# A change to a kernel

A Trainium2 kernel in raw Bass. Each change is traced through the code before it is run; then its result is given, and at the end why.

## The inputs

From the reference program:

~~~python
D_MODEL = 1024
BATCH = 1
SEQ = 512
DEPTH = 2
N_MIXERS = 3
N_A = len(range(0, DEPTH, N_MIXERS))
N_B = len(range(1, DEPTH, N_MIXERS))
N_C = len(range(2, DEPTH, N_MIXERS))
N_SUBLAYERS = 3
N_MOD = 3
CONV_WIDTH = 31
N_HEADS = 16
HEAD_DIM = D_MODEL // N_HEADS
Q_BLOCK = 128
POOL_WINDOWS = (2, 4, 8, 16)
POOL_GROUPS = len(POOL_WINDOWS)
POOL_GROUP_DIM = D_MODEL // POOL_GROUPS
D_FF = ((8 * D_MODEL // 3 + 127) // 128) * 128
EPS = 1e-6
kernel_name = "hybrid_conv_stickbreak_pool_macaron"
_drawn_inputs = setup_inputs
def setup_inputs(seed: int = 0) -> dict:
    key = jax.random.key(seed)
    ks = jax.random.split(key, 26)
    n = lambda k, shape, s: jax.random.normal(k, shape, jnp.float32) * s
    D, F, G = D_MODEL, D_FF, POOL_GROUP_DIM
    return {
        "x": n(ks[0], (BATCH, SEQ, D), 1.0),
        "c": n(ks[1], (BATCH, D), 1.0),
        "cond_w": n(ks[2], (D, D), D ** -0.5),
        "cond_b": n(ks[3], (D,), 0.02),
        "ada_w": n(ks[4], (DEPTH, D, N_SUBLAYERS * N_MOD * D), 0.1 * D ** -0.5),
        "ada_b": n(ks[5], (DEPTH, N_SUBLAYERS * N_MOD * D), 0.02),
        "norm_g": 1.0 + n(ks[6], (DEPTH, N_SUBLAYERS, D), 0.02),
        "ffn_w1": n(ks[7], (DEPTH, 2, D, F), D ** -0.5),
        "ffn_w3": n(ks[8], (DEPTH, 2, D, F), D ** -0.5),
        "ffn_w2": n(ks[9], (DEPTH, 2, F, D), F ** -0.5),
        "a_w_in": n(ks[10], (N_A, D, 2 * D), D ** -0.5),
        "a_b_in": n(ks[11], (N_A, 2 * D), 0.02),
        "a_dw": n(ks[12], (N_A, CONV_WIDTH, D), CONV_WIDTH ** -0.5),
        "a_dw_b": n(ks[13], (N_A, D), 0.02),
        "a_ln_g": 1.0 + n(ks[14], (N_A, D), 0.02),
        "a_ln_b": n(ks[15], (N_A, D), 0.02),
        "a_w_out": n(ks[16], (N_A, D, D), D ** -0.5),
        "a_b_out": n(ks[17], (N_A, D), 0.02),
        "b_w_qkv": n(ks[18], (N_B, D, 3 * D), D ** -0.5),
        "b_q_g": 1.0 + n(ks[19], (N_B, HEAD_DIM), 0.02),
        "b_k_g": 1.0 + n(ks[20], (N_B, HEAD_DIM), 0.02),
        "b_w_o": n(ks[21], (N_B, D, D), D ** -0.5),
        "p_w": n(ks[22], (N_C, POOL_GROUPS, G, G), G ** -0.5),
        "p_b": n(ks[23], (N_C, POOL_GROUPS, G), 0.02),
        "p_scale": 1.0 + n(ks[24], (N_C, D), 0.1),
    }
def setup_inputs(seed=0):
    import zlib
    import numpy as np
    out = dict(_drawn_inputs(seed))
    spreads = {}
    factors = {'cond_b': 8.0,
     'a_b_in': 4.394,
     'a_ln_g': 4.194,
     'a_ln_b': 4.71,
     'a_b_out': 2.816,
     'b_q_g': 8.0,
     'b_k_g': 22.63}
    for name, (base, spread) in spreads.items():
        noise = np.random.default_rng([zlib.crc32(name.encode()), seed]).standard_normal(out[name].shape)
        drawn = base * np.exp(spread * noise) if base else spread * noise
        out[name] = __import__('jax').numpy.asarray(drawn.astype(out[name].dtype))
    for name, factor in factors.items():
        out[name] = (out[name] * factor).astype(out[name].dtype)
    return out
~~~

## The kernel

This version passes the check below. Parts that the changes do not touch are left out, as marked.

~~~python
from contextlib import ExitStack
import numpy as np
import concourse.bass as bass
from concourse import mybir
F32 = mybir.dt.float32
F32R = mybir.dt.float32r
U32 = mybir.dt.uint32
ALU = mybir.AluOpType
ACT = mybir.ActivationFunctionType
P = 128
S = 512
D = 1024
F = 2816
KD = D // P
KF = F // P
HF = KF // 2
W = 31
PB = [5] * 6 + [6] * 2
TV = [W - 4 * b for b in PB]
PB_AT = [4 * sum(PB[:c]) for c in range(KD)]
PBM = max(PB)
PIVOT = 4
LAG = 2
CENTRED = {6: (0, 1, 2, 3, 4), 7: (5,)}
HEADS = 16
HD = D // HEADS
EPS = 1e-6
EXP_LN_SET = 6
NEG = -1.0e30
SIGNLESS = 0x7FFFFFFF
SLAB = KD * 2 * P
DOWN = HF * P
GW = 512
NFFN = 4
PIECE = [slice(512, 1280), slice(0, 512)]
QL = S + (S - P) + P + (S - 2 * P)
N_UP = [0, 50, 88, 142]
N_DOWN = [n + KF for n in N_UP]
N_CONV = N_DOWN[0] + 2 * KD
N_OUT = N_CONV + KD
N_QKV = N_DOWN[2] + 2 * KD
N_WO = N_QKV + 12
assert N_UP[1] == N_OUT + 4 and N_UP[2] == N_DOWN[1] + 2 * KD and N_UP[3] == N_WO + 4
VEC = {}
# ... lines 45 to 49 left out
NVEC = _at
START = [0, 1, 4, 5, 2, 3]
START_AT = [(0, 1), (2, 3), (4, 5), (6, 7), (8, 9), (0, 1)]
START_USE = [1, 1, 1, 1, 1, 2]
STEP0 = 1
Q_FFN = [6, 20, 31]
Q_BODIES = [11, 11, 7, 0]
Q_DOWN = 17
ENTRY = {0: 0, 1: 1, 3: 2, 4: 3, 5: 4, 6: 5}
FIRST = {0: N_UP[0], 1: N_CONV, 3: N_UP[1], 4: N_UP[2], 5: N_QKV, 6: N_UP[3]}
FFN_ENTRY = [0, 3, 4, 6]
FFN_TURN = [ENTRY[m] for m in FFN_ENTRY]
MODS = {0: (0, 0), 1: (0, 1), 3: (0, 2), 4: (1, 0), 5: (1, 1), 6: (1, 2)}
def trunk(nc, x_in, up_in, down_in, mix_in, ada_in, vec_in, dw_in, dwb_in, con_in, ind_in, sel_in, out):
    ctx = ExitStack()
    with ctx:
        def sb(name, shape, dt=F32):
            return ctx.enter_context(nc.sbuf_tensor(name, shape, dt))
        def sem(name):
            return ctx.enter_context(nc.semaphore(name))
        x = sb("x", [P, KD, S])
        with nc.sbuf_tensor("stk0", [P, 6, S], F32R) as stk0:
            pass
        act_tmp = sb("act_tmp", [P, 2, S])
        with nc.sbuf_tensor("sq_tmp", [P, 2, S], F32) as sq_tmp:
            pass
        parts = sb("parts", [P, 2, S], F32R)
        ss = sb("ss", [P, S])
        ada_acc = sb("ada_acc", [P, GW])
        fac_hi, fac_lo = parts[:, 0, :], parts[:, 1, :]
        ident = sb("ident", [P, P])
        ones = sb("ones", [P, P])
        ones_r = sb("ones_r", [P, P], F32R)
        st_r = sb("st_r", [P, 4], F32R)
# ... lines 84 to 91 left out
        st = sb("st", [P, 32])
        eps_col = st[:, 22:23]
# ... lines 94 to 98 left out
        with ExitStack() as scope:
            def ov(name, shape, dt=F32):
                return scope.enter_context(nc.sbuf_tensor(name, shape, dt))
# ... lines 102 to 140 left out
            ov("pad_f", [P, 2 * (KF - KD) * S - 2 * S])
            up_tmp = [ov(f"up_tmp{i}", [P, S])[:, :] for i in range(2)]
        with ExitStack() as scope:
            ov("pad_d", [P, 3 * SLAB])
            sel = ov("sel", [P, KD, P], F32R)
            y = ov("y", [P, 4, S])
            y_hi = ov("y_hi", [P, S], F32R)
            y_lo = ov("y_lo", [P, S], F32R)
            sel_f = ov("sel_f", [P, KD, P])
            con_f = ov("con_f", [P, 4, P])
            ind = ov("ind", [P, KD, 32])
            sq_qk = ov("sq_qk", [P, 2, S])
        stk = [stk0, stk1]
        K_HI, K_LO, Q_HI, Q_LO = range(4)
        ps = ctx.enter_context(nc.psum_tensor("ps", [P, 8, S], F32))
        pair = [[ps[:, 0, :], ps[:, 1, :]], [ps[:, 2, :], ps[:, 3, :]]]
        down_ps = [ps[:, 4, :], ps[:, 5, :]]
        row = ps[:, 6, :]
        ada_ps = ps[:, 7, 0:8]
        ada_rows = ps[:, 7, 0:P].rearrange("p (n r) -> p n r", n=4)
        ada_t = ps[:, 7, P:2 * P]
        mean_row = ps[:, 7, :]
        pivot_row = ps[:, 6, :]
        ln_sq, ln_sum = ps[:, 4, 0:4], ps[:, 0, 0:4]
        pivot_ps = ps[:, 7, 0:4]
        pivot_col, off_sq = st[:, 24:28], st[:, 28:32]
        zps = ps[:, :, :].rearrange("p b s -> p (b s)")
        x_in_s = [sem(f"x_in{i}") for i in range(2)]
        vec_s = sem("vec_in")
        stage_s = [sem(f"stage_in{i}") for i in range(10)]
        raw_s = [sem("raw0_in"), sem("raw1_in")]
        ada_s = sem("ada_in")
        dw_s = sem("dw_in")
        con_s = sem("con_in")
        out_s = sem("out_written")
        ones_done = sem("ones_done")
        hi_done = sem("hi_done")
        lo_done = sem("lo_done")
        slab_done = sem("slab_done")
        half_done = sem("half_done")
        ada_step = sem("ada_step")
        ada_col = sem("ada_col")
        ada_sum = sem("ada_sum")
        mod_done = sem("mod_done")
        e_done = sem("e_done")
        sq_done = sem("sq_done")
        ss_step = sem("ss_step")
        pivot_done = sem("pivot_done")
        pivot_kept = sem("pivot_kept")
        cen_done = sem("cen_done")
        lnsum_done = sem("lnsum_done")
        off_step = sem("off_step")
        stat_done = sem("stat_done")
        vec_step = sem("vec_step")
        sqrt_done = sem("sqrt_done")
        fac_step = sem("fac_step")
        facr_step = sem("facr_step")
        gs_done = sem("gs_done")
        gate_done = sem("gate_done")
        rdiag_done = sem("rdiag_done")
        row_done = sem("row_done")
        t_done = sem("t_done")
        hhi_done = sem("hhi_done")
        hsum_done = sem("hsum_done")
        ehi_done = sem("ehi_done")
        elo_done = sem("elo_done")
        e_used = sem("e_used")
        shift_step = sem("shift_step")
        bias_sum = sem("bias_sum")
        bias_done = sem("bias_done")
        fac_kept = sem("fac_kept")
        u0_done = sem("u0_done")
# ... lines 213 to 263 left out
        def vcol(name, i, n=1):
            return vec[:, VEC[name] + i:VEC[name] + i + n]
        def mod(layer, sub, which, i=0, n=KD):
            at = ((layer * 3 + sub) * 3 + which) * KD + i
            return mods[:, at:at + n]
        def f32(ap):
            return ap.bitcast(F32)
        def z_of(t, p):
            base = 3 * S * (t % 2)
            return zps[:, base + PIECE[p].start:base + PIECE[p].stop]
        def spread_bank(b):
            return down_ps[b % 2] if b < KD or b >= 14 else ps[:, 6 + b % 2, :]
        def restack(queue, c, groups):
            queue.wait_ge(u_done, c + 1)
            if c >= 3:
                queue.wait_ge(tapp_done, c - 2)
            n = S + PB[c] - 1
            for g in groups:
                for j in range(4):
                    at = TV[c] + PB[c] * j
                    queue.dma_start(u_blk[32 * j:32 * j + 32, c % 3, g, 0:n],
                                    u[32 * g:32 * g + 32, c % 2, at:at + n]).then_inc(ublk_s[c % 2], 16)
        def h_parts(m):
            return 4 * m + (4 if m > 2 else 0)
        def h_odd_parts(m):
            return 4 * m - (4 if m > 2 else 0)
        def ss_steps(m):
            return 6 * m + (m > 1) + max(0, m - 3)
        def entry(m):
            return (e_hi, e_lo) if m in (3, 6) else (h_hi, h_lo)
        shift_acc = act_tmp[:, 1, 0:2 * P]
        bias_ps = ps[:, 7, 16:18]
        c_wide, e_wide = (ada_acc[:, 32 * KD * i:32 * KD * (i + 1)].rearrange("p (k r) -> p k r", r=32) for i in range(2))
        def wide(ap):
            return ap.rearrange("p (k r) -> p k r", r=1).broadcast_to((P, KD, 32))
        def bias_steps(m):
            return ENTRY[m] + 1 + (2 if m else 0)
        def qk_square(c):
            return (sq_tmp if c % 4 >= 2 else sq_qk)[:, c % 2, :]
        def t_buf(c):
            return (sq_tmp if c % 4 >= 2 else act_tmp)[:, c % 2, :]
        @block.sync
        def _(sp):
            def load(n, src, cols=SLAB):
                if n >= 2:
                    sp.wait_ge(lo_done, n - 1)
                sp.dma_start(raw[n % 2][:, 0:cols], src).then_inc(raw_s[n % 2], 16)
            def load_ada(a):
                sp.wait_ge(ada_step, 4 * a + (STEP0 - 48))
                sp.dma_start(ada_raw[:, :, :].rearrange("p k n -> p (k n)"), ada_in[a, :, :]).then_inc(ada_s, 16)
            def up_loads(j, i, ada):
                for s in range(2):
                    sp.wait_ge(lo_done, N_UP[j] + 2 * i + s + 1)
                    sp.dma_start(raw[s][:, :], up_in[KF * j + 2 * i + 2 + s, :, :]).then_inc(raw_s[s], 16)
                    if ada:
                        load_ada(2 * (Q_FFN[j] + i) + s)
# ... lines 320 to 339 left out
            sp.dma_start(vec[:, :], vec_in).then_inc(vec_s, 16)
            sp.dma_start(ident[:, :], con_in[:, 0, :]).then_inc(vec_s, 16)
            def load_group(n):
                for s in range(2):
                    b, a = START_AT[n][s], 2 * START[n] + s
                    if START_USE[n] == 2:
                        sp.wait_ge(ada_sum, 1)
                    sp.dma_start(stage[b][:, :, :].rearrange("p k n -> p (k n)"), ada_in[a, :, :]).then_inc(stage_s[b], 16)
# ... lines 348 to 416 left out
        def _(pool):
            pool.memset(eps_col, EPS).then_inc(ones_done, 1)
            pool.memset(ones[:, :], 1.0).then_inc(ones_done, 1)
            def squares(m, c):
                if c == 0:
                    return
                pool.wait_ge(sq_done, KD * m + c + 1)
                if c > 1:
                    pool.wait_ge(ss_step, ss_steps(m) + c - 1)
                a = sq_tmp[:, 0, :] if c == 1 else ss[:, :]
                pool.tensor_tensor(ss[:, :], a, sq_tmp[:, c % 2, :], ALU.add).then_inc(ss_step, 1)
            def h_odds(m):
                for c in range(1, KD, 2):
                    pool.wait_ge(hhi_done, KD * m + c + 1)
                    pool.tensor_tensor(h_lo[:, c, :], t_buf(c), f32(h_hi[:, c, :]), ALU.subtract) \
                        .then_inc(h_odd_done, 1)
# ... lines 433 to 436 left out
            def v_add(c):
                pool.wait_ge(v_done, c + 1)
                if c > 1:
                    pool.wait_ge(vsum_step, c - 1)
                if c == PIVOT:
                    pool.wait_ge(pivot_done, 1)
                a = v[:, 0, :] if c == 1 else v_sum[:, :]
                pool.tensor_tensor(v_sum[:, :], a, v[:, c, :], ALU.add).then_inc(vsum_step, 1)
            pool.wait_ge(eye_done, 4)
            pool.wait_ge(dw_s, 32)
            def tap_matrices(c):
                if c >= 2:
                    pool.wait_ge(tapp_done, c - 1)
                n = 4 * PB[c]
                pool.tensor_tensor(
                    taps_w[:, c % 2, 0:n * 32].rearrange("p (t m) -> p t m", t=n),
                    eye_blk[:, :].rearrange("p (t m) -> p t m", t=1).broadcast_to((P, n, 32)),
                    dw_blk[:, PB_AT[c]:PB_AT[c] + n].rearrange("p (t m) -> p t m", m=1).broadcast_to((P, n, 32)),
                    ALU.mult).then_inc(tapw_done, 1)
            def distance_add(c):
                pool.wait_ge(sq_done, KD * 2 + c + 1)
                if c > 1:
                    pool.wait_ge(ss_step, ss_steps(2) + c - 1)
                a = prod[:, 0, :] if c == 1 else ss[:, :]
                pool.tensor_tensor(ss[:, :], a, prod[:, c, :], ALU.add).then_inc(ss_step, 1)
            tap_matrices(0)
            for c in range(KD):
# ... lines 464 to 478 left out
            def split_low(c):
                for k in range(2):
                    pool.wait_ge(qkhi_done, 2 * c + k + 1)
                    pool.tensor_tensor(parted[:, (K_LO, Q_LO)[k], :], qk[:, (KD + c, c)[k], :],
                                       f32(parted[:, (K_HI, Q_HI)[k], :]), ALU.subtract).then_inc(qklo_done, 1)
# ... lines 484 to 489 left out
        def _(act):
            def hi(n, cols=SLAB):
                act.wait_ge(raw_s[n % 2], 16 * (n // 2 + 1))
                if n >= 2:
                    act.wait_ge(slab_done, n - 1)
                act.activation(wsp[n % 2][:, 0, 0:cols], raw[n % 2][:, 0:cols], ACT.Copy).then_inc(hi_done, 1)
            def square(m, c, src, ready, value):
                act.wait_ge(ready, value)
                if c >= 2:
                    act.wait_ge(ss_step, ss_steps(m) + max(1, c - 2))
                act.activation(sq_tmp[:, c % 2, :], src, ACT.Square).then_inc(sq_done, 1)
            def table():
                act.wait_ge(ones_done, 2)
                act.activation(st[:, 20:21], ones[:, 0:1], ACT.Sqrt)
            def root(m):
                if m == 2:
                    act.wait_ge(vec_step, 4 * m + 1)
                    act.activation(st[:, 4:8], st[:, 0:4], ACT.Sqrt).then_inc(sqrt_done, 1)
                    return
                act.wait_ge(stat_done, m + 1)
                act.activation(st[:, 4:8], row[:, 0:4], ACT.Sqrt, bias=eps_col, scale=1.0 / D) \
                    .then_inc(sqrt_done, 1)
            def entry_high(m, c):
                if c == 0:
                    act.wait_ge(gs_done, (m if m < 2 else m - 1) + 1)
                act.activation(entry(m)[0][:, c, :], x[:, c, :], ACT.Copy, scale=gs[:, c:c + 1]).then_inc(ehi_done, 1)
            def h_his(m, layer, sub):
                for c in range(KD):
                    act.wait_ge(t_done, KD * m + c + 1)
                    if entry(m)[0] is h_hi:
                        if c < KD - 1:
                            act.wait_ge(e_used, (KD - 1) * ENTRY[m] + c + 1)
                        else:
                            act.wait_ge(slab_done, FIRST[m] + 1)
                    shift = mod(layer, sub, 0, c, 1)
                    if c % 2:
                        act.activation(t_buf(c), t_buf(c), ACT.Identity, bias=shift).then_inc(hsum_done, 1)
                        act.wait_ge(hsum_done, h_odd_parts(m) + c // 2 + 1)
                        act.activation(h_hi[:, c, :], t_buf(c), ACT.Copy).then_inc(hhi_done, 1)
                    else:
                        act.activation(h_hi[:, c, :], t_buf(c), ACT.Identity, bias=shift).then_inc(hhi_done, 1)
                    if c == 3:
                        hi(FIRST[m] + 2)
            def up_step(j, i, s, split=True, first=None, turn=None):
                n = N_UP[j] + 2 * i + s
                tmp = act_tmp[:, s, :]
                if first is not None:
                    tmp = up_tmp[0]
                    act.wait_ge(u0_done, 2 * ENTRY[first] + 1)
                    act.wait_ge(bias_done, bias_steps(first))
                    act.activation(tmp, tmp, ACT.Silu, bias=b0[:, 0:1]).then_inc(silu_done, 1)
                else:
                    act.wait_ge(slab_done, n + 1)
# ... lines 543 to 596 left out
            def distance(c):
                act.wait_ge(cen_done, c + 1)
                act.activation(prod[:, c, :], prod[:, c, :], ACT.Square).then_inc(sq_done, 1)
            for c in range(KD):
                if c == 0:
                    act.wait_ge(u0_done, 2 * ENTRY[1] + 1)
                    act.wait_ge(bias_done, bias_steps(1))
                    act.activation(prod[:, 0, :], prod[:, 0, :], ACT.Sigmoid, bias=b0[:, 1:2]).then_inc(sig_done, 1)
                else:
                    act.wait_ge(slab_done, N_CONV + c + 1)
# ... lines 607 to 615 left out
                act.wait_ge(u_done, c + 1)
                act.activation(v_odd[:, :], u[:, c % 2, 1:1 + S], ACT.Copy, scale=dw[:, c, 1:2]).then_inc(tap_one, 1)
                restack(act, c, (2, 3))
                for b in CENTRED.get(c, ()):
# ... lines 620 to 624 left out
            for c in range(KD):
                act.wait_ge(t_done, KD * 2 + c + 1)
                act.activation(t_buf(c), t_buf(c), ACT.Silu, scale=vcol("ln_g", c),
                               bias=vcol("ln_b", c)).then_inc(yact_done, 1)
                act.wait_ge(yact_done, c + 1)
                act.activation(h_hi[:, c, :], t_buf(c), ACT.Copy).then_inc(hhi_done, 1)
            def out_steps(n0, m, nxt):
                for i in range(4):
                    if i < 2:
                        hi(n0 + i + 2)
                    elif i == 2:
                        hi(nxt)
                    for d in (2 * i, 2 * i + 1):
                        square(m, d, x[:, d, :], x_done, KD * (m - 2) + d + 1)
                        entry_high(m, d)
                hi(nxt + 1)
# ... lines 641 to 650 left out
            def y_root(g):
                act.wait_ge(yv_done, g + 1)
                act.activation(y[:, 1, :], y[:, 0, :], ACT.Sqrt).then_inc(ysq_done, 1)
            for s in range(12):
                if 0 < s < 11:
# ... lines 656 to 672 left out
            def o_high(c):
                act.wait_ge(av_done, c + 1)
                act.activation(h_hi[:, c, :], ps[:, 6 + c % 2, :], ACT.Copy).then_inc(ohi_done, 1)
            def weights(t, p):
                act.wait_ge(cum_done, 2 * t + p + 1)
                if t >= 4 and p == 0:
                    act.wait_ge(av_done, t // 2 - 1)
                act.activation(a_f[:, t % 4, PIECE[p]], z_of(t, p), ACT.Exp).then_inc(a_done, 1)
            act.add_instruction(mybir.InstLoadActFuncSet(
                name=nc.get_next_instruction_name(), engine=mybir.EngineType.Activation, act_func_set_id=EXP_LN_SET))
            for t in range(HEADS):
                if t == 0:
                    act.wait_ge(bc_done, 2 * KD)
                for p in range(2):
# ... lines 687 to 693 left out
                    else:
                        act.wait_ge(abs_done, t + 1)
                    act.activation(w, w, ACT.Exp, scale=-1.0).then_inc(ln_step, 1)
                    act.wait_ge(ln_step, 5 * t + 2 * p + 2)
                    act.activation(w, w, ACT.Ln, bias=ones[:, 0:1]).then_inc(ln_step, 1)
                    if t >= 1:
                        weights(t - 1, p)
# ... lines 701 to 712 left out
        def _(dve):
            def lo(n, cols=SLAB):
                dve.wait_ge(hi_done, n + 1)
                dve.tensor_tensor(wsp[n % 2][:, 1, 0:cols], raw[n % 2][:, 0:cols], f32(wsp[n % 2][:, 0, 0:cols]), ALU.subtract) \
                    .then_inc(lo_done, 1)
            def ada_half(q, s, buf, acc):
                for k in range(4):
                    a = 8 * q + (STEP0 - 48) + 4 * s + k
                    w = e_col[:, 4 * s + k:4 * s + k + 1]
                    if s == 0 and k == 0:
                        dve.tensor_scalar(acc, buf[:, k, :], w, None, ALU.mult).then_inc(ada_step, 1)
                    else:
                        dve.wait_ge(ada_step, a)
                        dve.scalar_tensor_tensor(out=acc, in0=buf[:, k, :], scalar=w, in1=acc, op0=ALU.mult,
                                                 op1=ALU.add).then_inc(ada_step, 1)
            def ada_take(q, n=None):
                n = q if n is None else n
                dve.wait_ge(ada_sum, n + 1)
                if isinstance(q, int) and q < 2:
                    dst, b = e_pre[:, 4 * q:4 * q + 4], vcol("cond_b", 4 * q, 4)
                else:
                    dst = mods[:, :].rearrange("p (g n) -> p g n", n=4)[:, q - 2, :]
                    b = vcol("ada_b", 0, 144).rearrange("p (g n) -> p g n", n=4)[:, q - 2, :]
                dve.transpose(ada_t, ps[:, 7, 0:P]).then_inc(ada_col, 1)
                dve.wait_ge(ada_col, n + 1)
                dve.tensor_tensor(dst, ada_t.rearrange("p (n r) -> p n r", n=4)[:, :, 0], b, ALU.add).then_inc(mod_done, 1)
            def start_take(n):
                ada_take(START[n], n)
            def centre(c):
                dve.scalar_tensor_tensor(out=v[:, c, :], in0=mean_row, scalar=-1.0 / D, in1=v[:, c, :], op0=ALU.mult,
                                         op1=ALU.add).then_inc(vc_done, 1)
            def factor(m):
                vv, sd, y0, y1 = st[:, 0:4], st[:, 4:8], st[:, 8:12], st[:, 16:20]
                if m == 2:
                    dve.wait_ge(stat_done, m + 1)
                    dve.wait_ge(off_step, 3)
                    dve.scalar_tensor_tensor(out=vv, in0=ln_sq, scalar=1.0 / D, in1=off_sq, op0=ALU.mult,
                                             op1=ALU.subtract).then_inc(vec_step, 1)
                    centre(2)
                    dve.wait_ge(sqrt_done, m + 1)
                else:
                    dve.wait_ge(sqrt_done, m + 1)
                    dve.tensor_scalar(vv, row[:, 0:4], 1.0 / D, EPS, ALU.mult, ALU.add).then_inc(vec_step, 1)
                dve.reciprocal(y0, sd).then_inc(vec_step, 1)
                dve.wait_ge(vec_step, 4 * m + 2)
                dve.tensor_tensor(y1, y0, y0, ALU.mult).then_inc(vec_step, 1)
                dve.wait_ge(vec_step, 4 * m + 3)
                dve.scalar_tensor_tensor(out=y1, in0=y1, scalar=-0.5, in1=vv, op0=ALU.mult, op1=ALU.mult) \
                    .then_inc(vec_step, 1)
                dve.wait_ge(vec_step, 4 * m + 4)
                dve.scalar_tensor_tensor(out=sd, in0=y1, scalar=1.5, in1=y0, op0=ALU.add, op1=ALU.mult) \
                    .then_inc(fac_step, 1)
                dve.wait_ge(fac_step, m + 1)
                dve.tensor_copy(st_r[:, :], sd).then_inc(facr_step, 1)
                for part in range(2):
                    if part == 1:
                        dve.tensor_tensor(y0, sd, f32(st_r[:, :]), ALU.subtract).then_inc(facr_step, 1)
                    dve.wait_ge(facr_step, 2 * m + part + 1)
                    dve.tensor_tensor(
                        (fac_hi, fac_lo)[part].rearrange("p (c m) -> p c m", c=4),
                        ident[:, :].rearrange("p (c m) -> p c m", c=1).broadcast_to((P, 4, P)),
                        (f32(st_r[:, :]), y0)[part].rearrange("p (c m) -> p c m", m=1).broadcast_to((P, 4, P)),
                        ALU.mult).then_inc(rdiag_done, 1)
            def gains(m, layer, sub):
                dve.wait_ge(mod_done, 2 + 18 * layer + 6 * sub + 4 if m else 4)
                dve.scalar_tensor_tensor(out=gs[:, :], in0=mod(layer, sub, 1), scalar=1.0,
                                         in1=vcol("norm_g", (3 * layer + sub) * KD, KD), op0=ALU.add,
                                         op1=ALU.mult).then_inc(gs_done, 1)
            def entry_low(m, c):
                dve.wait_ge(ehi_done, KD * ENTRY[m] + c + 1)
                e = entry(m)
                dve.scalar_tensor_tensor(out=e[1][:, c, :], in0=x[:, c, :], scalar=gs[:, c:c + 1],
                                         in1=f32(e[0][:, c, :]), op0=ALU.mult, op1=ALU.subtract).then_inc(elo_done, 1)
            def shift_sums(m):
                n = FIRST[m]
                if m:
                    dve.wait_ge(raw_s[0], 16 * (n // 2 + 1))
# ... lines 790 to 792 left out
                for k in range(KD):
                    src, w = slab[:, 2 * k * P:2 * (k + 1) * P], mod(*MODS[m], 0, k, 1)
                    if k == 0:
                        dve.tensor_scalar(shift_acc, src, w, None, ALU.mult).then_inc(shift_step, 1)
                    else:
                        dve.wait_ge(shift_step, KD * ENTRY[m] + k)
                        dve.scalar_tensor_tensor(out=shift_acc, in0=src, scalar=w, in1=shift_acc, op0=ALU.mult,
                                                 op1=ALU.add).then_inc(shift_step, 1)
            def keep_bias(m):
                dve.wait_ge(bias_sum, ENTRY[m] + 1)
                if m == 1:
                    for b in range(2):
                        dve.tensor_tensor(b0[:, b:b + 1], bias_ps[:, b:b + 1], vcol("b_in", KD * b), ALU.add) \
                            .then_inc(bias_done, 1)
                    dve.drain().then_inc(bias_done, 1)
                else:
                    dve.tensor_copy(b0[:, :], bias_ps).then_inc(bias_done, 1)
            def first_factor(m, dst, src):
                if src is pair[0][0] or src is pair[0][1]:
                    dve.wait_ge(slab_done, FIRST[m] + 1)
                dve.wait_ge(fac_kept, ENTRY[m] + 1)
                return dve.tensor_tensor(dst, src, ss[:, :], ALU.mult)
            def h_lows(m, layer, sub):
# ... lines 816 to 823 left out
                for c in range(0, KD, 2):
# ... lines 825 to 829 left out
                    for b in (c, c + 1):
# ... lines 831 to 834 left out
                        dve.scalar_tensor_tensor(out=t_buf(b), in0=x[:, b, :], scalar=gs[:, b:b + 1],
                                                 in1=row, op0=ALU.mult, op1=ALU.mult).then_inc(t_done, 1)
                    if c == 4:
                        dve.tensor_copy(ss[:, :], row).then_inc(fac_kept, 1)
                    dve.wait_ge(hhi_done, KD * m + c + 1)
                    dve.scalar_tensor_tensor(out=h_lo[:, c, :], in0=t_buf(c), scalar=mod(layer, sub, 0, c, 1),
# ... lines 841 to 846 left out
            def gate(layer, sub, k, factor_):
                dve.wait_ge(mod_done, 2 + 18 * layer + 6 * sub + 6)
                dve.tensor_scalar(gt[:, :], mod(layer, sub, 2), 1.0, factor_, ALU.add, ALU.mult).then_inc(gate_done, 1)
                dve.wait_ge(gate_done, k)
            def x_add(d, src):
                dve.scalar_tensor_tensor(out=x[:, d, :], in0=src, scalar=gt[:, d:d + 1], in1=x[:, d, :],
                                         op0=ALU.mult, op1=ALU.add).then_inc(x_done, 1)
            def up_step(j, i, s, ada, split=True, take=True, first=None, turn=None, between=None):
                n = N_UP[j] + 2 * i + s
                f = KF * j + 2 * i + (s if turn is None else turn)
                tmp = act_tmp[:, s, :]
                if first is not None:
                    tmp = up_tmp[0]
                    for b in range(2 if first else 0):
                        first_factor(first, up_tmp[b], pair[0][b]).then_inc(u0_done, 1)
                    if first:
                        lo(n + 2)
                    dve.wait_ge(silu_done, f + 1)
                    dve.wait_ge(u0_done, 2 * ENTRY[first] + 2)
                    dve.scalar_tensor_tensor(out=tmp, in0=up_tmp[1], scalar=b0[:, 1:2], in1=tmp, op0=ALU.add,
                                             op1=ALU.mult).then_inc(g_full, 1)
# ... lines 868 to 890 left out
                    def first_half(s):
                        dve.wait_ge(ada_s, 16 * (2 * Q_FFN[0] - 11 + s))
                        ada_half(Q_FFN[0], s, ada_raw, ada_acc[:, :])
# ... lines 894 to 941 left out
            dve.wait_ge(ones_done, 2)
            dve.tensor_copy(ones_r[:, :], ones[:, :]).then_inc(ones_done, 1)
            dve.wait_ge(vec_s, 32)
            dve.tensor_copy(c_wide, wide(vcol("c", 0, KD))).then_inc(ada_step, 1)
# ... lines 946 to 948 left out
            def square_add(c):
                dve.wait_ge(sq_done, c + 1)
                if c > 1:
                    dve.wait_ge(ss_step, c - 1)
                a = sq_tmp[:, 0, :] if c == 1 else ss[:, :]
                dve.tensor_tensor(ss[:, :], a, sq_tmp[:, c % 2, :], ALU.add).then_inc(ss_step, 1)
            for c in range(1, 4):
                square_add(c)
# ... lines 957 to 968 left out
            def tap_steps(c, t):
                return sum(TV[:c]) - c + t - 1
            def taps(c, lo_t, hi_t):
                for t in range(lo_t, hi_t):
# ... lines 973 to 975 left out
                    if t == 0:
                        dve.tensor_scalar(dst, src, w, vcol("dw_b", c), ALU.mult, ALU.add).then_inc(tap_step, 1)
                    elif t >= 2:
                        if t == 3:
# ... lines 980 to 984 left out
            def combine(c):
                dve.wait_ge(tapp_done, c + 1)
                dve.wait_ge(vodd_done, c + 1)
                dve.tensor_tensor(v[:, c, :], v[:, c, :], down_ps[c % 2], ALU.add).then_inc(v_done, 1)
            def from_pivot(c):
                dve.wait_ge(pivot_done, 1)
                dve.wait_ge(v_done, c + 1)
                dve.scalar_tensor_tensor(out=prod[:, c, :], in0=pivot_row, scalar=-1.0 / (PIVOT * P), in1=v[:, c, :],
                                         op0=ALU.mult, op1=ALU.add).then_inc(cen_done, 1)
# ... lines 994 to 996 left out
            for j in range(4):
                b = slice(32 * j, 32 * j + 32)
                dve.tensor_copy(eye_blk[b, :], ident[b, b]).then_inc(eye_done, 1)
            for b in range(2):
                last = dve.memset(u[:, b, 0:W - 1], 0.0)
# ... lines 1002 to 1047 left out
            dve.wait_ge(off_step, 2)
            dve.tensor_scalar(off_sq, off_sq, EPS, None, ALU.subtract).then_inc(off_step, 1)
            factor(2)
            centre(3)
            centre(4)
            dve.wait_ge(row_done, 3)
            for c in range(KD + 1):
                if c < KD:
                    if c >= 4:
                        dve.wait_ge(h_done, h_parts(2) + c - 3)
                    dve.wait_ge(vc_done, c + 1)
                    dve.tensor_tensor(t_buf(c), v[:, c, :], row, ALU.mult).then_inc(t_done, 1)
                if c + 5 < KD:
                    centre(c + 5)
# ... lines 1062 to 1093 left out
            def head_factors(g):
                dve.wait_ge(ind_done, 2 * (g + 1))
                dve.tensor_scalar(y[:, 0, :], ps[:, 6 + g, :], 1.0 / HD, EPS, ALU.mult, ALU.add).then_inc(yv_done, 1)
                dve.wait_ge(ysq_done, g + 1)
                dve.reciprocal(y[:, 2, :], y[:, 1, :]).then_inc(yn_step, 1)
# ... lines 1099 to 1112 left out
            def normalise(b):
                dve.wait_ge(bc_done, b + 1)
                dve.scalar_tensor_tensor(out=qk[:, b, :], in0=qk[:, b, :], scalar=vcol("qk_g", 1) if b >= KD else q_gain,
                                         in1=spread_bank(b), op0=ALU.mult, op1=ALU.mult).then_inc(qkn_done, 1)
            def split_qk(c):
                dve.wait_ge(qkn_done, KD + c + 1 if c < 2 else 2 * KD)
                if c >= 1:
                    dve.wait_ge(stk_s[(c - 1) % 2], 128 * ((c - 1) // 2 + 1))
                dve.tensor_copy(parted[:, K_HI, :], qk[:, KD + c, :]).then_inc(qkhi_done, 1)
                dve.tensor_copy(parted[:, Q_HI, :], qk[:, c, :]).then_inc(qkhi_done, 1)
# ... lines 1123 to 1153 left out
            def magnitude(t):
                dve.wait_ge(z_done, 2 * t + 2)
                dve.tensor_scalar(sp_abs[:, t % 2, PIECE[1]].bitcast(U32), z_of(t, 1).bitcast(U32), SIGNLESS, None,
                                  ALU.bitwise_and).then_inc(abs_done, 1)
            def softplus(t, p):
                w = sp_abs[:, t % 2, PIECE[p]]
                dve.wait_ge(ln_step, 5 * t + 2 * p + 3)
                dve.scalar_tensor_tensor(out=w, in0=z_of(t, p), scalar=0.0, in1=w, op0=ALU.max, op1=ALU.add) \
                    .then_inc(sp_done, 1)
                dve.wait_ge(sp_done, 2 * t + p + 1)
                if t >= 1:
                    dve.wait_ge(cum_done, 2 * t)
                dve.tensor_copy(sp_hi[:, PIECE[p]], w).then_inc(sphi_done, 1)
                dve.wait_ge(sphi_done, 2 * t + p + 1)
                dve.tensor_tensor(sp_lo[:, PIECE[p]], w, f32(sp_hi[:, PIECE[p]]), ALU.subtract).then_inc(splo_done, 1)
            def o_low(c):
                dve.wait_ge(ohi_done, c + 1)
                dve.tensor_tensor(h_lo[:, c, :], ps[:, 6 + c % 2, :], f32(h_hi[:, c, :]), ALU.subtract) \
                    .then_inc(o_done, 1)
# ... lines 1173 to 1204 left out
        def _(pe):
            def triple(dst, a_hi_, a_lo_, b_hi_, b_lo_, start, stop):
                pe.matmul(dst, a_hi_, b_hi_, start=start, stop=False, skip_group_check=True)
                pe.matmul(dst, a_hi_, b_lo_, start=False, stop=False, skip_group_check=True)
                return pe.matmul(dst, a_lo_, b_hi_, start=False, stop=stop, skip_group_check=True)
# ... lines 1210 to 1249 left out
            def first_slab(m):
# ... lines 1251 to 1254 left out
                for k in range(KD):
                    if k == (3 if m else 5):
                        sums(m)
                    if k == 6 and m == 0:
                        start_group(4)
                    if k == (5 if m else 7):
# ... lines 1261 to 1272 left out
            def bias_sums(m):
                pe.wait_ge(shift_step, KD * (ENTRY[m] + 1))
                if m in (1, 4):
                    pe.wait_ge(mod_done, (Q_DOWN + 2 if m == 1 else Q_FFN[1] + 10) + 1)
                for b in range(2):
                    last = pe.matmul(bias_ps[:, b:b + 1], shift_acc[:, b * P:(b + 1) * P], ones[:, 0:1], start=True,
                                     stop=True, skip_group_check=True)
                last.then_inc(bias_sum, 1)
            def two_chunks_in_turn(slot, banks):
                w = wsp[slot]
                for b in range(2):
                    for k in range(KD):
                        at = slice((2 * k + b) * P, (2 * k + b + 1) * P)
                        last = triple(banks[b], w[:, 0, at], w[:, 1, at], h_hi[:, k, :], h_lo[:, k, :],
                                      k == 0, k == KD - 1)
                    last.then_inc((half_done, slab_done)[b], 1)
            def stats(m):
                sums(m)
                spread(m)
            def sums(m):
                def add(src, first, stop, sem_):
                    for c in range(4):
                        last = pe.matmul(row[:, c:c + 1], src[:, c * P:(c + 1) * P], ones[:, 0:1],
                                         start=(first and c == 0), stop=stop, skip_group_check=True)
                    if sem_ is not None:
                        last.then_inc(sem_, 1)
                if m:
                    pe.wait_ge(ss_step, ss_steps(m) + 7)
                    add(ss, True, True, stat_done)
                    return
                pe.wait_ge(ss_step, ss_steps(m) + 6)
                add(ss, True, False, None)
                pe.wait_ge(sq_done, KD * m + KD)
                add(sq_tmp[:, 1, :], False, True, stat_done)
            def spread(m):
                pe.wait_ge(rdiag_done, 2 * m + 1)
                pe.matmul(row, ones_r[:, :], fac_hi, start=True, stop=False)
                pe.wait_ge(rdiag_done, 2 * m + 2)
                pe.matmul(row, ones_r[:, :], fac_lo, start=False, stop=True).then_inc(row_done, 1)
            def ada_reduce(q):
                pe.wait_ge(ada_step, 8 * q + (STEP0 - 40))
                for b in range(4):
                    last = pe.matmul(ada_rows[32 * b:32 * b + 32, :, :], ones[:, 0:32],
                                     ada_acc[:, :].rearrange("p (n b r) -> p n b r", n=4, b=4)[:, :, b, :],
                                     start=True, stop=True, skip_group_check=True)
                last.then_inc(ada_sum, 1)
            def start_group(n):
# ... lines 1320 to 1335 left out
            def up_step(j, i, s, m, ada, at_k=2):
                pe.wait_ge(lo_done, N_UP[j] + 2 * i + s + 1)
                reduce_ = (lambda: ada_reduce(Q_FFN[j] + i - 1)) if ada and s == 1 else None
                two_chunks(s, pair[s], m, reduce_, at_k).then_inc(slab_done, 1)
# ... lines 1340 to 1382 left out
            def conv_in(c):
                if c == 2:
                    third_slab(N_CONV + 2, pair[0], u0_done, 2 * ENTRY[1] + 2)
                    return
                pe.wait_ge(lo_done, N_CONV + c + 1)
                if c > 2:
                    pe.wait_ge(u_done, c - 1)
                if c == 0:
                    first_slab(1).then_inc(slab_done, 1)
                    return
                two_chunks(c % 2, pair[c % 2], 1 if c == 1 else None, pivot if c == PIVOT + LAG else None, 6) \
                    .then_inc(slab_done, 1)
            def token_sums(dst, src, start, stop):
                for b in range(4):
                    last = pe.matmul(dst[:, b:b + 1], src[:, b * P:(b + 1) * P], ones[:, 0:1],
                                     start=(start and b == 0), stop=stop, skip_group_check=True)
                return last
            def pivot():
                pe.wait_ge(vsum_step, PIVOT - 1)
                pe.matmul(pivot_row, ones[:, :], v_sum[:, :], start=True, stop=True)
                token_sums(pivot_ps, v_sum, True, True).then_inc(pivot_done, 1)
            def conv_taps(c):
                pe.wait_ge(tapw_done, c + 1)
                pe.wait_ge(ublk_s[c % 2], 256 * (c // 2 + 1))
                if c >= 2:
                    pe.wait_ge(v_done, c - 1)
                for t in range(PB[c]):
                    for g in range(4):
                        at = (g * PB[c] + t) * 32
                        last = pe.matmul(ps[32 * g:32 * g + 32, 4 + c % 2, :], taps_w[:, c % 2, at:at + 32],
                                         u_blk[:, c % 3, g, t:t + S], start=(t == 0), stop=(t == PB[c] - 1),
                                         skip_group_check=True)
                last.then_inc(tapp_done, 1)
# ... lines 1416 to 1424 left out
            pe.wait_ge(v_done, KD)
            pe.matmul(mean_row, ones[:, :], v[:, KD - 1, :], start=False, stop=True).then_inc(mean_done, 1)
            token_sums(ln_sum, v_sum, True, False)
            token_sums(ln_sum, v[:, KD - 1, :], False, True).then_inc(lnsum_done, 1)
            pe.wait_ge(ss_step, ss_steps(2) + 6)
            token_sums(ln_sq, ss, True, False)
            pe.wait_ge(sq_done, KD * 2 + KD)
            token_sums(ln_sq, prod[:, KD - 1, :], False, True).then_inc(stat_done, 1)
            spread(2)
            for i in range(4):
# ... lines 1435 to 1443 left out
            def head_sums(g):
                pe.wait_ge(con_s, 48)
                pe.wait_ge(qksq_done, 4 * g + 4)
                for j in range(4):
                    last = pe.matmul(ps[32 * j:32 * j + 32, 6 + g // 2, :], ind[:, (4 * g + j) % KD, :],
                                     qk_square(j), start=(g % 2 == 0), stop=(g % 2 == 1), skip_group_check=True)
                last.then_inc(ind_done, 1)
            def head_spread(b):
                pe.wait_ge(y_done, 2 * (b // KD) + 2)
                if 2 <= b < 14:
                    pe.wait_ge(qkn_done, b - 1)
                w = sel[:, b % KD, :]
                pe.matmul(spread_bank(b), w, y_hi[:, :], start=True, stop=False)
                pe.matmul(spread_bank(b), w, y_lo[:, :], start=False, stop=True).then_inc(bc_done, 1)
# ... lines 1458 to 1487 left out
            def span(base, c, q0):
                return slice(base + at_key[c] + q0 - P * c, base + at_key[c] + S - P * c)
# ... lines 1490 to 1513 left out
            def suffix(t, p):
                base = 3 * S * (t % 2)
                blocks = ((1, 2, 3), (0,))[p]
                for part in (sp_hi, sp_lo):
                    pe.wait_ge(sphi_done if part is sp_hi else splo_done, 2 * t + p + 1)
                    for c in blocks:
                        for later in range(c, 4):
                            last = pe.matmul(zps[:, span(base, c, P * later)],
                                             con[:, 2 if later == c else 3, :],
                                             part[:, span(0, later, P * later)],
                                             start=False, stop=(part is sp_lo), skip_group_check=True)
                last.then_inc(cum_done, 1)
            def values(c2):
                pe.wait_ge(a_done, 4 * c2 + 4)
                if c2 >= 2:
                    pe.wait_ge(o_done, c2 - 1)
                for c in range(4):
                    for half in range(2):
                        cols = slice(P * c2 + HD * half, P * c2 + HD * (half + 1))
                        last = pe.matmul(ps[HD * half:HD * half + HD, 6 + c2 % 2, P * c:S], v_f[:, c, cols],
                                         a_f[:, (2 * c2 + half) % 4, span(0, c, P * c)], start=(c == 0), stop=(c == 3),
                                         skip_group_check=True)
                last.then_inc(av_done, 1)
            def keep_clock(n):
                pe.wait_ge(qkn_done, 2 * KD - 2)
                for _ in range(n):
                    pe.matmul(ps[:, 7, :], con[:, 0, :], con[:, :, :].rearrange("p c n -> p (c n)"), start=True,
                              stop=True, skip_group_check=True)
# ... lines 1542 to 1571 left out
def kernel(**inputs):
# ... lines 1573 to 1575 left out
    def cols(v):
        return np.ascontiguousarray(v.reshape(-1, P).T)
    def slabs(w, rows, width):
        w = w.reshape(-1, w.shape[-2] // (rows * P), rows, P, w.shape[-1] // width, width)
        return w.transpose(0, 4, 1, 3, 2, 5).reshape(-1, P, rows * width)
# ... lines 1581 to 1607 left out
    for name, v in (("x_t", x_t), ("up", up), ("down", down), ("mix", mix), ("ada", ada), ("vec", vec), ("dw", dw), ("dw_blk", dw_blk),
# ... lines 1609 to 1611 left out
        args.append(nc.dram_tensor(name + "_d", v.shape, F32, kind="ExternalInput").ap())
    out = nc.dram_tensor("out_t", (P, KD, S), F32, kind="ExternalOutput").ap()
# ... lines 1614 to 1618 left out
~~~

## The check

Each version is built for the chip and then run in the instruction-level simulator with its race detector on. The run must end, and the outputs must be finite and agree with the reference within bounds. A version can fail by a data race, a semaphore race, a deadlock, NaN or inf, wrong values, a read of memory that it has not written, or a refusal by the build. The simulator fills memory that was never written with NaN and refuses most reads of bytes that still belong to an earlier tile.

## Change 1, to the kernel above

~~~diff
--- before.py
+++ after.py
@@ -156,6 +156,8 @@
         pair = [[ps[:, 0, :], ps[:, 1, :]], [ps[:, 2, :], ps[:, 3, :]]]
         down_ps = [ps[:, 4, :], ps[:, 5, :]]
         row = ps[:, 6, :]
+        row_t = ss[:, 0:P]
+        row_cols = row_t.rearrange("p (c r) -> p c r", c=4)[:, :, 0]
         ada_ps = ps[:, 7, 0:8]
         ada_rows = ps[:, 7, 0:P].rearrange("p (n r) -> p n r", n=4)
         ada_t = ps[:, 7, P:2 * P]
@@ -191,6 +193,7 @@
         lnsum_done = sem("lnsum_done")
         off_step = sem("off_step")
         stat_done = sem("stat_done")
+        stat_col = sem("stat_col")
         vec_step = sem("vec_step")
         sqrt_done = sem("sqrt_done")
         fac_step = sem("fac_step")
@@ -289,6 +292,8 @@
             return 4 * m - (4 if m > 2 else 0)
         def ss_steps(m):
             return 6 * m + (m > 1) + max(0, m - 3)
+        def stat_cols(m):
+            return m + 1 - (m > 2)
         def entry(m):
             return (e_hi, e_lo) if m in (3, 6) else (h_hi, h_lo)
         shift_acc = act_tmp[:, 1, 0:2 * P]
@@ -506,8 +511,8 @@
                     act.wait_ge(vec_step, 4 * m + 1)
                     act.activation(st[:, 4:8], st[:, 0:4], ACT.Sqrt).then_inc(sqrt_done, 1)
                     return
-                act.wait_ge(stat_done, m + 1)
-                act.activation(st[:, 4:8], row[:, 0:4], ACT.Sqrt, bias=eps_col, scale=1.0 / D) \
+                act.wait_ge(stat_col, stat_cols(m))
+                act.activation(st[:, 4:8], row_cols, ACT.Sqrt, bias=eps_col, scale=1.0 / D) \
                     .then_inc(sqrt_done, 1)
             def entry_high(m, c):
                 if c == 0:
@@ -751,8 +756,11 @@
                     centre(2)
                     dve.wait_ge(sqrt_done, m + 1)
                 else:
+                    dve.wait_ge(stat_done, m + 1)
+                    dve.transpose(row_t, ps[:, 6, 0:P]).then_inc(stat_col, 1)
+                    dve.wait_ge(stat_col, stat_cols(m))
+                    dve.tensor_scalar(vv, row_cols, 1.0 / D, EPS, ALU.mult, ALU.add).then_inc(vec_step, 1)
                     dve.wait_ge(sqrt_done, m + 1)
-                    dve.tensor_scalar(vv, row[:, 0:4], 1.0 / D, EPS, ALU.mult, ALU.add).then_inc(vec_step, 1)
                 dve.reciprocal(y0, sd).then_inc(vec_step, 1)
                 dve.wait_ge(vec_step, 4 * m + 2)
                 dve.tensor_tensor(y1, y0, y0, ALU.mult).then_inc(vec_step, 1)
@@ -768,6 +776,13 @@
                     if part == 1:
                         dve.tensor_tensor(y0, sd, f32(st_r[:, :]), ALU.subtract).then_inc(facr_step, 1)
                     dve.wait_ge(facr_step, 2 * m + part + 1)
+                    if m != 2:
+                        dve.tensor_tensor(
+                            (fac_hi, fac_lo)[part].rearrange("p (b c i) -> p b c i", b=4, c=4),
+                            ident[:, :].rearrange("p (b c i) -> p b c i", b=4, c=1).broadcast_to((P, 4, 4, 32)),
+                            (f32(st_r[:, :]), y0)[part].rearrange("p (b c i) -> p b c i", b=1, i=1).broadcast_to((P, 4, 4, 32)),
+                            ALU.mult).then_inc(rdiag_done, 1)
+                        continue
                     dve.tensor_tensor(
                         (fac_hi, fac_lo)[part].rearrange("p (c m) -> p c m", c=4),
                         ident[:, :].rearrange("p (c m) -> p c m", c=1).broadcast_to((P, 4, P)),
@@ -1291,9 +1306,9 @@
                 spread(m)
             def sums(m):
                 def add(src, first, stop, sem_):
-                    for c in range(4):
-                        last = pe.matmul(row[:, c:c + 1], src[:, c * P:(c + 1) * P], ones[:, 0:1],
-                                         start=(first and c == 0), stop=stop, skip_group_check=True)
+                    for b in range(4):
+                        last = pe.matmul(ps[32 * b:32 * b + 32, 6, 0:P], ones[:, 0:32], src[:, b * P:(b + 1) * P],
+                                         start=first, stop=stop, skip_group_check=True)
                     if sem_ is not None:
                         last.then_inc(sem_, 1)
                 if m:
~~~

### Trace

1. The hunks in diff order:
   - `row_t = ss[:, 0:P]`, and `row_cols` as columns 0, 32, 64, 96 of it.
   - New semaphore `stat_col`.
   - New count `stat_cols(m)`.
   - `root(m)` for m != 2: waits `stat_col` and reads `row_cols` (SBUF) instead of `row[:, 0:4]` (bank 6).
   - `factor(m)` for m != 2: waits `stat_done`, transposes `ps[:, 6, 0:P]` into `ss`, waits `stat_col`, forms `vv`, then waits `sqrt_done`.
   - Factor diagonals for m != 2: `(b c i)` layout.
   - `sums(m)`: four matmuls to `ps[32b:32b+32, 6, 0:P]`, with `ones[:, 0:32]` stationary and 128 columns of `src` moving.

2. Values of the sums. For b=0 the output is 32 partitions by 128 columns. Every partition 0..31, column j, holds the sum over features for token j. For b=3, partitions 96..127 hold tokens 384..511. The source is `[128,128]` fp32 and the output is 512 bytes of one bank. The output starts at 0, 32, 64 or 96, matching a column tile. Operands are legal, in the same form as `ada_reduce`.

3. Do the four `start=first` flags clear each other's bits, where the old code set only c == 0? The Trainium skill's PSUM page says that the zero region on trn2 is the bank times the quadrants written. Each b writes its own quadrant, so the clears are disjoint. For m=0 the first `add(ss, True, False, None)` sets bits on columns 0..127 in all quadrants. `add(sq_tmp[:, 1, :], False, True, stat_done)` then accumulates on exactly these columns. For m=6 a single add with start and stop suffices.

4. Transpose. VectorE transposes 32x32 blocks, so out[32b+i, 32c+r] = in[32b+r, 32c+i], which is token 128b+32c+i. `row_cols` takes r=0, giving column c at partition 32b+i. Checks: partition 0 has tokens 0, 32, 64, 96; partition 37 (b=1, i=5) has 133, 165, 197, 229; partition 127 has 415, 447, 479, 511. All 128x128 input words were written by the four matmuls, so no unwritten word is read.

5. Does the diagonal layout put each factor back at its token? Output column 128b'+32c+i gets `ident[p, 32b'+i] * st[p, c]`, nonzero only at p=32b'+i. The ones matmul in `spread` sums over p and yields st[32b'+i, c] at column 128b'+32c+i. Column 165 gives b'=1, c=1, i=5: partition 37, column 1, token 165. This agrees with step 4. The m=2 path still produces its statistics with `token_sums`, and retains the old layout, so the two conventions never mix.

6. Shapes of that instruction. `ident` with b=4, c=1 leaves i=32, shape (P,4,1,32), broadcast to (P,4,4,32). The scalar has shape (P,1,4,1), broadcast likewise. The output is 4·4·32 = 512 columns. Three free dimensions are used; the Trainium skill's VectorE operand page names three 3-D patterns for this layout, and the SBUF page gives a 4-D tensor layout. The partition step is one row, and both inputs start at partition 0. The destination stays F32R written by VectorE, as before. `continue` skips the old multiply, so `rdiag_done` still rises twice per m.

7. Counts. `stat_col` rises once each for m = 0, 1, 3, 4, 5, 6; `stat_cols` gives 1, 2, 3, 4, 5, 6. `stat_done` is also raised for m=2, so `m + 1` holds with that included. `vec_step` still rises four times per m: at m=3 `vv` makes 13, reciprocal 14, y1 15, second y1 16, and the waits 14, 15, 16 fit. Moving `vv` ahead of `sqrt_done` changes no value. `root(2)` still waits for 9.

8. Is writing `ss` while somebody uses it a race? PE reads all 512 columns, then raises `stat_done` on the last matmul; the skill's TensorE page says matmuls complete in program order. VectorE waits for that value. The final adder of `ss` is behind PE's `ss_step` wait, 6 for m=0 and `ss_steps(m) + 7` otherwise, so that writer is ordered too. For m=0 the last square stays in `sq_tmp[:, 1, :]`, read before `stat_done`.

9. After the transpose, VectorE waits `stat_col` before its own read, as the skill requires for a same-engine read after write. ACT reads `row_cols` under the same semaphore and raises `sqrt_done`, which VectorE waits for. The next write of `ss` is `dve.tensor_copy(ss[:, :], row)` at c == 4, behind both. Later Pool writes need fresh `sq_done`, which follow ACT's root in queue order and, through `x_done` (after m=1 through `cen_done`), VectorE's own reads. Earlier `first_factor` reads of `ss` precede the transpose on VectorE, and the intervening Pool adds already replaced those bytes.

10. `parts` takes the address released by `sq_tmp`. Can fac writes hit it early? They still follow `stat_done`, which PE raises after reading `sq_tmp[:, 1, :]` for m=0, and after its `ss_step` wait otherwise. The order is preserved.

11. Bank 6. The new output spans 128 columns rather than 4. The old start flag already cleared the bank, and the writes already shared it with any reader, so a collision test by bank sees the same pair. Prior row readers (`t_buf` products, the `ss` copy, `o_low`) feed the matmuls that lead to these sums. ACT no longer reads the bank. `spread(m)` rewrites it after `rdiag_done` 2m+1, later than the transpose on VectorE.

12. Can ACT's new dependence on VectorE close a cycle? ACT `root(m)` now needs VectorE to reach `factor(m)`; VectorE then needs `sqrt_done`. Within this pair the transpose precedes the wait. A cycle would need VectorE to want a later ACT product before `factor(m)`. The printed ACT order has `hi(nxt + 1)` at the end of `out_steps`, and `hi(FIRST[m] + 2)` in `h_his`, which already waits `t_done` for c=3 and so follows the factor. The matching `lo(n + 2)` sits in `up_step` after `first_factor`. Lines around the `root` and `factor` calls are left out; no printed line shows a cycle.

13. Weighing: layout, counts and ordering all close. The riskiest new access is the transpose write into `ss`, closed by `dve.wait_ge(stat_done, m + 1)` before it and by `sqrt_done` after it. The residual doubt is the unseen queue order of step 12 and acceptance of the broadcast patterns. The forecast is a pass.

Verdict before the run: it passes the check (chance of passing: 83 in 100).

### Result

The version passed the check. It also gave the right result on a Trainium2 chip.

## Why change 1 passed

A near version failed with a data race:

~~~text
PsumBankConflict: PSUM bank conflict (core 0): Activation READ(ps) and the earlier DVE READ(ps) both use PSUM bank 6, partitions 0-31, and nothing orders them: the earlier instruction is DVE instruction #28 and engine Activation is only synchronized with DVE instructions through #27.
Prior Instruction I-2484 : DVE TensorScalarPtr wait:S[stat_col]>=1 out=[dt.float32@st_set:[[32, 128], [1, 4]]] in=[dt.float32@ps_set+3200:[[4096, 128], [32, 4]], 0.0009765625, 0.000001] op0=AluOpType.mult reverse0=False op1=AluOpType.add reverse1=False apply_transpose=False is_tensor_scalar_addr=False is_scalar_tensor_tensor=False is_tensor_tensor_scan=False negate_second_output=False  update:S[vec_step]++1
[cut]
~~~

From that version to this one:

~~~diff
--- before.py
+++ after.py
@@ -157,5 +157,5 @@
         down_ps = [ps[:, 4, :], ps[:, 5, :]]
         row = ps[:, 6, :]
-        row_t = ps[:, 6, P:2 * P]
+        row_t = ss[:, 0:P]
         row_cols = row_t.rearrange("p (c r) -> p c r", c=4)[:, :, 0]
         ada_ps = ps[:, 7, 0:8]
~~~

The easiest place to break is the pair of readers of `row_cols`. After `stat_col`, ACT runs `act.activation(st[:, 4:8], row_cols, ACT.Sqrt, ...)`, and VectorE runs `dve.tensor_scalar(vv, row_cols, ...)`. The change moves this second read ahead of `dve.wait_ge(sqrt_done, m + 1)`, so nothing orders the two reads. In the old code both read bank 6, but that wait put VectorE's read after ACT's.

`row_t = ss[:, 0:P]` keeps the new order right: both read SBUF, where two reads do not conflict. Of the statistics reads in `factor(m)` and `root(m)` for m != 2, only the transpose reads bank 6, and ACT starts after its `stat_col` increment.

The near version had `row_t = ps[:, 6, P:2 * P]`. Its message names the VectorE `TensorScalarPtr` I-2484, waiting `S[stat_col]>=1` and reading `ps_set+3200`. That offset is 6·512 + 128, with step 32, which is `row_cols` in bank 6. ACT is synchronized only through VectorE #27, one instruction short of #28; its own instruction is cut off and is likely the `Sqrt` of `root(0)`.

The rule is in the message and the PSUM page: two engines on one bank and quadrant need ordering, reads against reads included. The near version on a chip: not run.

The token layout agrees between the transpose and the `(b c i)` diagonals.

The trace in hindsight. The forecast was right. Step 11 comes nearest to the deciding point with "ACT no longer reads the bank". Step 7 treats the moved `vv` only as a matter of value and counts, and step 13 names the transpose's write into `ss` as the riskiest access. Step 9 names both reads of `row_cols` under `stat_col`, but does not say that nothing orders them against each other. Step 11's quoted words are too wide as written: `o_high` on ACT still reads `ps[:, 6 + c % 2, :]`, which is bank 6 for even c. They hold for `root(m)`, which is what the step needed. Steps 4 and 5 recount: token 165 sits at partition 37, column 1. Step 7's 13 to 16 for m=3 also holds. The run settles the doubts of steps 12 and 13: no deadlock arose, and the build took the broadcast patterns. Step 12 rested partly on left-out lines around the calls of `root` and `factor`.

To carry over. When a read is moved ahead of the wait that ordered it after another engine's read, check which memory both now read: in PSUM two reads of one bank and quadrant by different engines still need ordering, in SBUF they do not conflict.
